# A change to a kernel

A Trainium2 kernel in raw Bass. Each change is traced through the code before it is run; then its result is given, and at the end why.

## The inputs

From the reference program:

~~~python
D_MODEL = 1024
BATCH = 1
SEQ = 256
DEPTH = 1
GRID_W = 64
N_MEM = 256
EPS = 1e-6
ATT_HEADS = 8
ATT_KV_HEADS = 2
ATT_HEAD_DIM = 64
ATT_WIDTH = ATT_HEADS * ATT_HEAD_DIM
KV_WIDTH = ATT_KV_HEADS * ATT_HEAD_DIM
ROPE_THETA = 10000.0
Q_BLOCK = 128
SGU_GROUPS = 4
SGU_WIDTH = 512
SGU_GROUP_CH = SGU_WIDTH // SGU_GROUPS
SGU_CHUNK = 128
IN_COLS = ATT_WIDTH + 2 * KV_WIDTH + 2 * SGU_WIDTH + 2 * D_MODEL
X_HEADS = 4
X_HEAD_DIM = 128
X_WIDTH = X_HEADS * X_HEAD_DIM
N_GROUPS = 4
EXPERTS_PER_GROUP = 4
N_EXPERTS = N_GROUPS * EXPERTS_PER_GROUP
TOP_K = 2
D_EXPERT = 512
DEPTH_2 = 2
N_MIXERS = 4
HEADS_PER_GROUP = 4
GROUP_WIDTH = D_MODEL // N_MIXERS
HD = GROUP_WIDTH // HEADS_PER_GROUP
MIX_WIDTH = N_MIXERS * GROUP_WIDTH
NSA_HEADS = HEADS_PER_GROUP
NSA_CMP_LEN = 32
NSA_CMP_STRIDE = 16
NSA_CMP_HIDDEN = 4 * HD
NSA_SEL_LEN = 64
NSA_TOPK = 16
NSA_WINDOW = 512
DIFF_HEADS = HEADS_PER_GROUP
DIFF_QK_DIM = HD // 2
DIFF_V_DIM = HD
GLA_HEADS = HEADS_PER_GROUP
HG_DK = HD
def setup_inputs(seed=0):
    out = dict(first_inputs(seed))
    for name, value in second_inputs(seed + 1).items():
        if name != "x":
            out[name + "_2"] = value
    return out
def setup_inputs(seed=0):
    import zlib
    import numpy as np
    out = dict(_drawn_inputs(seed))
    spreads = {}
    factors = {'nsa_qk_gain_2': 3.591,
     'diff_qk_gain_2': 3.562,
     'gla_norm_2': 2.947,
     'hgrn_norm_2': 3.634,
     'ple_norm_2': 19.249,
     'diff_lambda_2': 2.776,
     'diff_norm_2': 4.055}
    for name, (base, spread) in spreads.items():
        noise = np.random.default_rng([zlib.crc32(name.encode()), seed]).standard_normal(out[name].shape)
        drawn = base * np.exp(spread * noise) if base else spread * noise
        out[name] = __import__('jax').numpy.asarray(drawn.astype(out[name].dtype))
    for name, factor in factors.items():
        out[name] = (out[name] * factor).astype(out[name].dtype)
    return out
~~~

## The kernel

This version passes the check below. Parts that the changes do not touch are left out, as marked.

~~~python
from contextlib import ExitStack, contextmanager
import math
import numpy as np
import concourse.bass as bass
from concourse import mybir
F32 = mybir.dt.float32
F32R = mybir.dt.float32r
ALU = mybir.AluOpType
ACT = mybir.ActivationFunctionType
AXX = mybir.AxisListType.X
P = 128
SEQ = 256
# ... lines 13 to 27 left out
MH = 4
# ... lines 29 to 83 left out
class Signal:
    def __init__(self, sem):
        self.sem, self.total, self.base = sem, 0, 0
    def inc(self, ins, by=1):
        ins.then_inc(self.sem, by)
        self.total += by
        return ins
    def at(self, k):
        return self.base + k
# ... lines 93 to 107 left out
def build(nc, ctx, A, consts_dram, const_cols, out):
# ... lines 109 to 122 left out
    def stage():
        for s in signals.values():
            s.base = s.total
# ... lines 126 to 140 left out
    psum = ctx.enter_context(nc.psum_tensor("psum", [P, 8 * BANK], F32))
    def bank(b, n=1):
# ... lines 143 to 183 left out
    class Experts:
        def __init__(self, gate, up, down, n_experts, n_chunks):
            self.gate, self.up, self.down, self.E, self.C = gate, up, down, n_experts, n_chunks
            self.steps = n_experts * n_chunks
            self.n0 = ws.count
# ... lines 189 to 191 left out
            ws.count = self.n0 - 4 + 12 * self.steps
# ... lines 193 to 199 left out
        def number(self, k, i, cur=True):
            if not cur:
                k -= 8
            return (self.n0 + k, 0) if isinstance(i, int) and i == 0 else (self.n0 - 4 + k, i)
# ... lines 204 to 247 left out
                    N_EXP2, FF_STEPS)
        stream_matrix(A["ple_w_proj_2"][i])
        stream_matrix(A["ple_w_gate_2"][i])
    RAW, FINE = ws.RAW, ws.FINE
    params_loaded = S("params_loaded")
    arrived = [ctx.enter_context(nc.semaphore(f"piece_in_raw_slot{s}")) for s in range(RAW)]
    hi_ready, lo_ready, used = (ctx.enter_context(nc.semaphore(n)) for n in
                                ("piece_hi_ready", "piece_lo_ready", "pieces_used"))
    def count_after(num, off=1):
        return num[1] * 12 + (num[0] + off)
    def raw_view(buf, slots, num, a, width):
        w = buf[:, num[0] % slots, :].rearrange("p (a n) -> p a n", a=a)
        return w if width * a == 1024 else w[:, :, 0:width]
    def then_registers(e):
        e.sem_inc(passed_waits, 1)
    def load_piece(sp, num, src, a, width):
        if not (isinstance(num[1], int) and num[0] + 12 * num[1] < RAW):
            sp.wait_ge(lo_ready, count_after(num, 1 - RAW))
            if not isinstance(num[1], int):
                then_registers(sp)
        sp.dma_start(raw_view(ring, RAW, num, a, width), src).then_inc(arrived[num[0] % RAW], 16)
    def make_hi(e, num, a=2, width=FF):
        e.wait_ge(arrived[num[0] % RAW], num[1] * 16 + 16 * (num[0] // RAW + 1))
        if not (isinstance(num[1], int) and num[0] + 12 * num[1] < FINE):
            e.wait_ge(used, count_after(num, 1 - FINE))
        sc.activation(raw_view(ring_hi, FINE, num, a, width), raw_view(ring, RAW, num, a, width), ACT.Copy) \
            .then_inc(hi_ready, 1)
    def make_lo(e, num, a=2, width=FF):
        e.wait_ge(hi_ready, count_after(num))
        v.tensor_tensor(raw_view(ring_lo, FINE, num, a, width), raw_view(ring, RAW, num, a, width),
                        raw_view(ring_hi, FINE, num, a, width).bitcast(F32), ALU.subtract).then_inc(lo_ready, 1)
    def make_his(e, pcs):
        for p in pcs:
            make_hi(e, (p.n, 0), p.a, p.width)
    def make_los(e, pcs):
        for p in pcs:
            make_lo(e, (p.n, 0), p.a, p.width)
    def not_early(pcs):
        return [p for p in pcs if not p.early]
    def three_passes(out_, lhsT, rhs, start, stop):
        pe.matmul(out_, lhsT[0], rhs[0], start=start, stop=False)
        pe.matmul(out_, lhsT[0], rhs[1], start=False, stop=False)
        return pe.matmul(out_, lhsT[1], rhs[0], start=False, stop=stop)
    passed_waits = ctx.enter_context(nc.semaphore("passed_waits"))
    to_load, to_take = list(ws.items), list(ws.items)
    taken = [0]
    def take(n):
        got = [to_take.pop(0) for _ in range(n)]
        taken[0] = got[-1].n + 1
        return got
    def take_early():
        got = [p for p in to_take[:ws.AHEAD] if isinstance(p, Piece)]
        for p in got:
            p.early = True
            taken[0] = p.n + 1
        return got
    def issue_loads(sp):
        while to_load and isinstance(to_load[0], Piece) and to_load[0].n + 1 - RAW <= taken[0]:
            p = to_load.pop(0)
            load_piece(sp, (p.n, 0), p.src, p.a, p.width)
    def sync_stage(block):
        @block.sync
        def _(sp):
            issue_loads(sp)
    def transposes(jobs, width, dst, scale=None):
        done, free_v, free_s = S("transposed"), S("bank_copied_dve"), S("bank_copied_act")
        split = isinstance(dst, tuple)
        groups = [list(range(i, min(i + 4, len(jobs)))) for i in range(0, len(jobs), 4)]
        assert len(groups) <= 8
        with stage() as block:
            sync_stage(block)
            @block.tensor
            def _(e):
                for g, group in enumerate(groups):
                    for m, n in enumerate(group):
                        last = pe.transpose(psum[0:width, g * BANK + m * P:g * BANK + (m + 1) * P], jobs[n], ident)
                    done.inc(last)
            def source(g, n0, a, b):
                return psum[0:width, g * BANK + a - n0:g * BANK + b - n0]
            def parts(group):
# ... lines 328 to 338 stand in the diff
                            if k is None:
                                last = v.tensor_tensor(dst[1][:, a:b], source(g, n0, a, b), hi, ALU.subtract)
                            else:
                                last = v.scalar_tensor_tensor(out=dst[1][:, a:b], in0=source(g, n0, a, b), scalar=k,
                                                              in1=hi, op0=ALU.mult, op1=ALU.subtract)
                        free_v.inc(last)
                    elif g % 2 == 0:
                        e.wait_ge(done.sem, done.at(g + 1))
                        free_v.inc(v.tensor_copy(dst[:, n0:todo[-1][1]], source(g, n0, n0, todo[-1][1])))
            @block.scalar
            def _(e):
                for g, group in enumerate(groups):
# ... lines 351 to 356 stand in the diff
                        last = sc.activation(to[:, a:b], source(g, n0, a, b), ACT.Copy, scale=1.0 if k is None else k)
                    free_s.inc(last)
    def row_rms(block, src, rinv, junk, ss, rms):
        sq, rms_done = S("squares_summed"), S("rms_done")
        @block.scalar
        def _(e):
            for h in range(HALVES):
                sq.inc(sc.activation(junk[:, h, :], src[:, h, :], ACT.Square, accum_out=ss[:, h:h + 1]))
            e.wait_ge(sq.sem, sq.at(HALVES))
            rms_done.inc(sc.activation(rms, ss, ACT.Sqrt, scale=1.0 / D, bias=eps))
    def flat(pair):
        return tuple(t[:].rearrange("p k n -> p (k n)") for t in pair)
    def normed_T(src, gain, dst, xn=None):
        with ExitStack() as st:
            if xn is None:
                xn = tmp(st, "xn", [P, HALVES, D])
            ss, rms, rinv = (tmp(st, n, [P, HALVES]) for n in ("ss", "rms", "rinv"))
            dve = S("dve_chain")
            with stage() as block:
                sync_stage(block)
                row_rms(block, src, rinv, xn, ss[:], rms[:])
                rms_done = S("rms_done")
                @block.vector
                def _(e):
                    e.wait_ge(rms_done.sem, rms_done.at(1))
                    dve.inc(v.reciprocal(rinv[:], rms[:]))
                    e.wait_ge(dve.sem, dve.total)
                    for h in range(HALVES):
                        dve.inc(v.tensor_scalar(xn[:, h, :], src[:, h, :], rinv[:, h:h + 1], None, ALU.mult))
            transposes([xn[:, h, k * P:(k + 1) * P] for k in range(KT) for h in range(HALVES)], P,
                       flat(dst), scale=gain[:])
    def product(lhsT, kt, cols, copy_to=None, add_to=None):
        chunks = [(c, min(FF, cols - c)) for c in range(0, cols, FF)]
        per = kt // 2
        got = take(per * len(chunks))
        of_chunk = [got[n * per:(n + 1) * per] for n in range(len(chunks))]
        to_split = [not_early(c) for c in of_chunk] + [take_early()]
        free_v, free_s = S("bank_copied_dve"), S("bank_copied_act")
        with stage() as block:
            sync_stage(block)
            @block.tensor
            def _(e):
                for n, (c, width) in enumerate(chunks):
                    if n >= 4:
                        e.wait_ge(free_v.sem, free_v.at(n - 3))
                        if add_to is None:
                            e.wait_ge(free_s.sem, free_s.at(n - 3))
                    for q, p in enumerate(of_chunk[n]):
                        e.wait_ge(lo_ready, p.n + 1)
                        w = [raw_view(r, FINE, (p.n, 0), 2, width) for r in (ring_hi, ring_lo)]
                        for a in range(2):
                            k = 2 * q + a
                            for h in range(HALVES):
                                last = three_passes(bank((2 * n + h) % 8)[:, 0:width],
                                                    [x_[:, k, h * P:(h + 1) * P] for x_ in lhsT], [w_[:, a, :] for w_ in w],
                                                    k == 0, k == kt - 1)
                        last.then_inc(used, 1)
            @block.vector
            def _(e):
                make_los(e, to_split[0])
                for n, (c, width) in enumerate(chunks):
                    make_los(e, to_split[n + 1])
                    e.wait_ge(used, of_chunk[n][-1].n + 1)
                    if add_to is None:
                        free_v.inc(v.tensor_copy(copy_to[:, 0, c:c + width], bank(2 * n % 8)[:, 0:width]))
                    else:
                        for h in range(HALVES):
                            to = add_to[:, h, c:c + width]
                            last = v.tensor_tensor(to, to, bank((2 * n + h) % 8)[:, 0:width], ALU.add)
                        free_v.inc(last)
            @block.scalar
            def _(e):
                make_his(e, to_split[0])
                for n, (c, width) in enumerate(chunks):
                    make_his(e, to_split[n + 1])
                    if add_to is None:
                        e.wait_ge(used, of_chunk[n][-1].n + 1)
                        free_s.inc(sc.activation(copy_to[:, 1, c:c + width], bank((2 * n + 1) % 8)[:, 0:width], ACT.Copy))
    def product_T(rhsT, dst):
        got = take(KT // 2)
        to_split = not_early(got) + take_early()
        copied = S("bank_copied_dve")
        with stage() as block:
            sync_stage(block)
            @block.tensor
            def _(e):
                for q, p in enumerate(got):
# ... lines 444 to 455 left out
            def _(e):
                make_los(e, to_split)
                e.wait_ge(used, got[-1].n + 1)
                copied.inc(v.tensor_copy(dst[:], psum[:, 0:4 * BANK].rearrange("p (j n) -> p j n", j=4)[:, :, 0:SEQ]))
    def last_bc(ap, n):
        return ap.unsqueeze(len(ap.shape)).to_broadcast([*ap.shape, n])
    def row_bc(ap, groups):
        for _ in groups:
            ap = ap.unsqueeze(1)
        return ap.to_broadcast([P, *groups, ap.shape[-1]])
    def group_norms(items):
        dve, act, sums, roots = S("dve_chain"), S("act_chain"), S("group_sums"), S("group_roots")
        with ExitStack() as st:
# ... lines 469 to 472 left out
            with stage() as block:
                sync_stage(block)
                @block.vector
                def _(e):
                    for (src, _, _, _), q in zip(items, sq):
                        dve.inc(v.tensor_tensor(q[:], src, src, ALU.mult))
                    e.wait_ge(dve.sem, dve.total)
                    for q, s_ in zip(sq, ss):
                        sums.inc(v.tensor_reduce(s_[:], q[:], AXX, ALU.add))
                    for i, (src, dst, gain, d) in enumerate(items):
                        e.wait_ge(roots.sem, roots.at(i + 1))
                        dve.inc(v.reciprocal(ss[i][:], rt[i][:]))
                        e.wait_ge(dve.sem, dve.total)
                        dve.inc(v.tensor_tensor(dst, src, last_bc(ss[i][:], d), ALU.mult))
                        e.wait_ge(dve.sem, dve.total)
                        dve.inc(v.tensor_tensor(dst, dst, row_bc(gain, [HALVES, n[i]]), ALU.mult))
                @block.scalar
                def _(e):
                    for i, (_, _, _, d) in enumerate(items):
                        e.wait_ge(sums.sem, sums.at(i + 1))
                        roots.inc(sc.activation(rt[i][:], ss[i][:], ACT.Sqrt, scale=1.0 / d, bias=eps))
    def attend(jobs, scale):
# ... lines 495 to 499 left out
        for j in jobs:
            j["nh"], j["tiles"], j["rows"] = len(j["heads"]), (j["keys"] + P - 1) // P, min(P, j["keys"])
            total = j["nh"] * j["tiles"]
            j["groups"] = [(a, min(a + 4, total)) for a in range(0, total, 4)]
            n_kept += "keep" in j
            j["kept"], j["pT0"] = n_kept, n_pT
            n_pT += len(j["groups"])
            n_pT_s += len(j["groups"]) == 2
            j["pT_s"] = n_pT_s
        with ExitStack() as st:
# ... lines 510 to 523 left out
            with stage() as block:
                sync_stage(block)
                @block.tensor
                def _(e):
                    def score(m):
# ... lines 529 to 533 left out
                        for h, (qT, kT, _) in enumerate(j["heads"]):
# ... lines 535 to 538 left out
                    for m in range(len(jobs)):
# ... lines 540 to 544 left out
                        for a, b in j["groups"]:
# ... lines 546 to 551 left out
                        if len(j["groups"]) == 2:
                            e.wait_ge(pT_s.sem, pT_s.at(j["pT_s"]))
                        for h, (_, _, vals) in enumerate(j["heads"]):
# ... lines 555 to 559 left out
                def _(e):
                    step = make_step(e)
                    def shift(m):
# ... lines 563 to 567 left out
                        if "mask" in j:
                            step(v.scalar_tensor_tensor(out=E, in0=s_, scalar=scale, in1=row_bc(j["mask"], [j["nh"]]),
                                                        op0=ALU.mult, op1=ALU.add))
                        else:
                            step(v.tensor_scalar(E, s_, scale, None, ALU.mult))
# ... lines 573 to 576 left out
                    for m in range(len(jobs)):
# ... lines 578 to 582 left out
                        a, b = j["groups"][0]
# ... lines 584 to 588 left out
                        if len(j["groups"]) == 2:
# ... lines 590 to 592 left out
                        if j.get("accumulate"):
                            O = O_[m % 2][:, 0:j["nh"] * j["dv"]].rearrange("p (h k) -> p h k", h=j["nh"])
                            step(v.tensor_tensor(O, o_, last_bc(ri, j["dv"]), ALU.mult))
                            step(v.tensor_tensor(j["dst"], j["dst"], O, ALU.add))
                        else:
                            step(v.tensor_tensor(j["dst"], o_, last_bc(ri, j["dv"]), ALU.mult))
                @block.scalar
                def _(e):
# ... lines 601 to 612 left out
                    for m in range(len(jobs)):
                        j, E, s_, PT, t_, o_ = views(m)
                        if len(j["groups"]) == 2:
                            a, b = j["groups"][1]
# ... lines 617 to 619 left out
    def dense_experts(group, combine, tag):
# ... lines 621 to 625 left out
        def programs(st):
# ... lines 627 to 629 left out
            def tensor(e):
                def body(i, cur, prev, done):
                    if cur:
                        for part, to in enumerate((G, U)):
# ... lines 634 to 663 left out
            def scalar(e):
                def body(i, cur, prev, done):
# ... lines 666 to 681 left out
                    if i is None:
                        make_his(e, group.next)
                group.iterations(e, body)
            def vector(e):
# ... lines 686 to 691 left out
                def body(i, cur, prev, done):
# ... lines 693 to 695 left out
                    if prev:
# ... lines 697 to 700 left out
                        v.tensor_tensor(h_lo[:], s_g[:], h_hi[:].bitcast(F32), ALU.subtract).then_inc(hid.sem, 1)
                    if one and ((prev and not prev[2]) or done == 0):
                        add_outputs(0)
                        e.wait_ge(y_out.sem, group.steps + y_out.at(0) if i is None else i + y_out.at(-1))
# ... lines 705 to 716 left out
                    if i is None:
# ... lines 718 to 722 left out
    def experts_sync(block, group):
        @block.sync
        def _(sp):
            issue_loads(sp)
            assert to_load.pop(0) is group
            def body(i, cur, prev, done):
# ... lines 729 to 733 left out
    def take_group():
        first = [to_take.pop(0) for _ in range(8)]
        group = to_take.pop(0)
        group.early = sum(p.early for p in first)
        for _ in range(4):
            last = to_take.pop(0)
        taken[0] = last.n + 1
        group.next = take_early()
# ... lines 742 to 756 left out
    def sparse_experts(group, xn, gain, tag):
# ... lines 758 to 765 left out
        end = group.n0 + 12 * group.steps
        def gathers(cur):
            return cur and cur[3] and not (C > 1 and isinstance(cur[0], int) and cur[0] == E - 1)
        def used_before(i):
            return end if i is None else count_after(group.number(0, i), 0)
        def programs(st):
# ... lines 772 to 779 left out
            def first_gather():
                d, g, c, h, l = (S(n) for n in ("first_dispatch", "first_gathered", "first_scaled", "first_hi", "first_lo"))
                with stage() as block:
# ... lines 783 to 788 left out
                    def _(e):
# ... lines 790 to 793 left out
                        l.inc(v.tensor_tensor(xg_lo[:], xg[:], xg_hi[:].bitcast(F32), ALU.subtract))
# ... lines 795 to 798 left out
            def tensor(e):
# ... lines 800 to 809 left out
                def body(i, cur, prev, done):
# ... lines 811 to 821 left out
                    if done is not None:
                        e.wait_ge(ret_p, done + 2)
# ... lines 824 to 828 left out
                    if done is not None:
                        e.wait_ge(ret_ok, done + 2)
                        e.wait_ge(y_ok, done + 2)
                        for h in range(HALVES):
                            for c in range(2):
                                to = bank((5 if h == 0 else 3) + c)
                                for m, y in enumerate((y_hi, y_lo)):
# ... lines 836 to 838 left out
                    if cur:
                        gate_or_up(1, range(2, 4), i)
                        if gathers(cur):
# ... lines 842 to 844 left out
                            elif done is not None:
                                e.wait_ge(added, done * 2 + 3)
                            gather_rows(xn, disp).then_inc(gathered, 1)
                    if prev:
                        e.wait_ge(hT_lo, i)
                        if done is not None:
                            e.wait_ge(added, done * 2 + 4)
# ... lines 852 to 861 left out
            def scalar(e):
                def body(i, cur, prev, done):
# ... lines 864 to 866 left out
                    if done is not None:
# ... lines 868 to 879 left out
                    if done is not None:
                        e.wait_ge(ret_t, done + 2)
# ... lines 882 to 889 left out
                    if i is None:
                        make_his(e, group.next)
                group.iterations(e, body)
            def vector(e):
                def body(i, cur, prev, done):
                    if done is not None:
                        make_dispatch(ret, done).then_inc(ret_p, 1)
# ... lines 897 to 899 left out
                    if done is not None:
                        e.wait_ge(y_hi_ok, done + 2)
                        v.tensor_tensor(y_lo[:], Y, y_hi[:].bitcast(F32), ALU.subtract).then_inc(y_ok, 1)
# ... lines 903 to 908 left out
                    if prev:
                        e.wait_ge(hT_hi, i)
                        v.tensor_tensor(h_lo[:].rearrange("p j s -> p (j s)"), bank(2),
                                        h_hi[:].rearrange("p j s -> p (j s)").bitcast(F32), ALU.subtract).then_inc(hT_lo, 1)
                        for k in (8, 9):
                            make_lo(e, group.number(k, i, cur), 1, 1024)
                    if done is not None:
                        col = slice(done + 1, done + 2) if isinstance(done, int) else bass.ds(done + 1, 1)
                        for h in range(HALVES):
                            e.wait_ge(scattered, done * 2 + 3 + h)
# ... lines 919 to 922 left out
                            e.wait_ge(added, done * 2 + 3 + h)
# ... lines 924 to 930 left out
                    if gathers(cur):
# ... lines 932 to 934 left out
                        v.tensor_tensor(xg_lo[:], xg[:], xg_hi[:].bitcast(F32), ALU.subtract).then_inc(xg_ok, 1)
                    if i is None:
# ... lines 937 to 945 left out
        group = take_group()
# ... lines 947 to 970 left out
    def all_tokens_experts(combine):
        group = take_group()
# ... lines 973 to 980 left out
        for s in counted:
            s.total += group.steps
    def route(jobs, finish):
        done = S("router_ready")
        with stage() as block:
            sync_stage(block)
            @block.tensor
            def _(e):
                for w, c, n in jobs:
                    for h in range(HALVES):
                        for k in range(KT):
                            for m, part in enumerate(xT):
                                last = pe.matmul(bank(h)[:, c:c + n], part[:, k, h * P:(h + 1) * P].bitcast(F32),
                                                 w[:, k, :], start=(k == 0 and m == 0), stop=(k == KT - 1 and m == 1))
                done.inc(last)
            finish(block, done)
    logits_psum = psum[:, 0:HALVES * BANK].rearrange("p (h c) -> p h c", h=HALVES)
    def make_step(e):
        dve = S("dve_chain")
        def step(ins, sig=dve):
            sig.inc(ins)
            e.wait_ge(sig.sem, sig.total)
# ... lines 1003 to 1010 left out
    def top_two_weights(e, step, scores, n, out_w, out_mask, t, other=None):
# ... lines 1012 to 1017 left out
        step(v.tensor_tensor(best2, best2, best1, ALU.subtract), diff_ready)
# ... lines 1019 to 1022 left out
        if other is not None:
# ... lines 1024 to 1028 left out
    def hybrid_mixers(layer, L2):
# ... lines 1030 to 1051 left out
        with stage() as block:
            @block.sync
            def _(sp):
                for dst, src in loads:
                    params_loaded.inc(sp.dma_start(dst[:], src), 16)
                params_loaded.inc(sp.dma_start(pos[:], A["nsa_cmp_pos_2"][layer]), 16)
                issue_loads(sp)
                sp.wait_ge(params_loaded.sem, params_loaded.total)
        normed_T(x, g_attn2[layer], xT)
        product(xT, KT, IN2_COLS, copy_to=u)
        def uc(name, lo=0, width=None):
            a, w = IN2[name]
            return u[:, :, a + lo:a + (w if width is None else lo + width)]
        def heads_of(ap, d):
            return ap.rearrange("p h (n d) -> p h n d", d=d)
        with ExitStack() as st:
# ... lines 1068 to 1106 left out
            with stage() as block:
                sync_stage(block)
                @block.vector
                def _(e):
# ... lines 1111 to 1118 left out
                    ready.inc(v.tensor_tensor(blocks_split[1][:], blocks[:], blocks_split[0][:].bitcast(F32), ALU.subtract))
# ... lines 1120 to 1137 left out
                def _(e):
# ... lines 1139 to 1145 left out
                    root.inc(sc.activation(crt[:], css[:], ACT.Sqrt, scale=1.0 / HD, bias=eps[0:N_CMP, :]))
                @block.tensor
                def _(e):
                    e.wait_ge(ready.sem, ready.at(3))
                    for q, p in enumerate(got):
# ... lines 1151 to 1172 left out
            for h in range(HALVES):
                dst = mix[:, h, 0:MH * HD].rearrange("p (n d) -> p n d", d=HD)
# ... lines 1175 to 1177 left out
                jobs.append(dict(heads=[(q, ckT[:], [ckv[:, 1, :]]) for q in qs], keys=N_CMP, dv=HD, dst=dst,
                                 weight=weight(0), mask=const("cmp_add")[:, h * N_CMP:(h + 1) * N_CMP],
                                 keep=const("cmp_mul")[:, h * N_CMP:(h + 1) * N_CMP]))
                for b, keys, vals in ((1, MH, "vs"), (2, MH + 1, "vw")):
                    n = (h + 1) * P
                    jobs.append(dict(heads=[(q, qT[:, keys, 0:n], [uc(vals)[:, k, :] for k in range(h + 1)]) for q in qs],
                                     keys=n, dv=HD, dst=dst, weight=weight(b), accumulate=True,
                                     mask=const("causal")[:, h * SEQ:h * SEQ + n]))
            attend(jobs, HD ** -0.5)
        with ExitStack() as st:
# ... lines 1188 to 1192 left out
            for src, dst in ((dq, dqT), (dk, dkT)):
                transposes([src[:, h, n, :] for n in range(n2) for h in range(HALVES)], DIFF_QK,
                           dst[:].rearrange("p n t -> p (n t)"))
            prod, dots = tmp(st, "lam_prod", [P, 2, DIFF_QK]), tmp(st, "lam_dots", [P, 2])
            dots_ready, exp_ready = S("group_sums"), S("exp_ready")
            with stage() as block:
                sync_stage(block)
                @block.vector
                def _(e):
# ... lines 1202 to 1206 left out
                    step(v.tensor_tensor(lam[:, 0:1], dots[:, 1:2], dots[:, 0:1], ALU.subtract))
# ... lines 1208 to 1216 left out
            attend([dict(heads=[(dqT[:, n, h * P:(h + 1) * P], dkT[:, n, 0:(h + 1) * P],
                                 [uc("dv", (n // 2) * HD, HD)[:, k, :] for k in range(h + 1)]) for n in range(n0, n0 + 4)],
                         keys=(h + 1) * P, dv=HD, dst=o8[:, h, n0:n0 + 4, :], weight=weight,
                         mask=const("causal")[:, h * SEQ:h * SEQ + (h + 1) * P])
                    for h in range(HALVES) for n0 in (0, 4)], DIFF_QK ** -0.5)
# ... lines 1222 to 1232 left out
        def linear_attention(q, k, log_g, vals, groups, dk, dst):
            nh = P // dk
            with ExitStack() as st:
# ... lines 1236 to 1242 left out
                for g in range(groups):
# ... lines 1244 to 1281 left out
                    with stage() as block:
                        sync_stage(block)
                        @block.tensor
                        def _(e):
# ... lines 1286 to 1298 left out
                            for m, (h, n) in enumerate(jobs):
# ... lines 1300 to 1304 left out
                                for s, l in enumerate(in_half):
# ... lines 1306 to 1315 left out
                        def _(e):
                            def take_out(m):
                                h, n = jobs[m]
                                e.wait_ge(o.sem, o.at(m + 1))
                                taken_o.inc(v.tensor_copy(dst[:, h, g * nh + n, :], bank(6 + m % 2)[:, 0:HD]))
                            for m, (h, n) in enumerate(jobs):
# ... lines 1322 to 1327 left out
                                e.wait_ge(masked.sem, masked.total)
                                sums.inc(v.tensor_reduce(summed[:, m % 2, :], pairs[:].rearrange("p l t -> p t l"),
                                                         AXX, ALU.add))
                                e.wait_ge(sums.sem, sums.total)
# ... lines 1332 to 1335 left out
                        def _(e):
                            for m, (h, n) in enumerate(jobs):
# ... lines 1338 to 1342 left out
        def gated_output(o, gain, gate_name, dst):
            sig, dve = S("gates_ready"), S("dve_chain")
            with ExitStack() as st:
                sg = tmp(st, "sg", [P, HALVES, MH * HD])
                group_norms([(o[:], heads_of(dst, HD), gain[:], HD)])
                with stage() as block:
# ... lines 1349 to 1353 left out
                    def _(e):
                        e.wait_ge(sig.sem, sig.at(1))
                        dve.inc(v.tensor_tensor(dst, dst, sg[:], ALU.mult))
        with ExitStack() as st:
# ... lines 1358 to 1361 left out
            with stage() as block:
# ... lines 1363 to 1380 left out
                def _(e):
                    act = S("act_chain")
                    e.wait_ge(abs_ready.sem, abs_ready.at(1))
                    act.inc(sc.activation(ab[:], ab[:], ACT.Exp, scale=-1.0))
                    e.wait_ge(act.sem, act.total)
                    log_ready.inc(sc.activation(ab[:], ab[:], ACT.Ln, scale=1.0, bias=const("all_ones")[:, 0:1]))
# ... lines 1387 to 1389 left out
        with ExitStack() as st:
# ... lines 1391 to 1395 left out
            with stage() as block:
                sync_stage(block)
                @block.scalar
                def _(e):
# ... lines 1400 to 1403 left out
                    sig.inc(sc.activation(k1[:], uc("rf"), ACT.Sigmoid, scale=-1.0))
# ... lines 1405 to 1407 left out
                def _(e):
                    step = make_step(e)
                    if layer:
                        step(v.tensor_tensor(top[:], hg_logits[:, 0, :], hg_logits[:, 1, :], ALU.max))
                        step(v.tensor_tensor(ex[:], hg_logits[:], row_bc(top[:], [LAYERS]), ALU.subtract), lb_ready)
# ... lines 1413 to 1432 left out
    with stage() as block:
        @block.sync
        def _(sp):
            for n, (dst, src) in enumerate(small):
                (params_loaded if n < 3 else rest_loaded).inc(sp.dma_start(dst, src), 16)
            issue_loads(sp)
            sp.wait_ge(params_loaded.sem, params_loaded.total)
# ... lines 1440 to 1473 left out
    with ExitStack() as L1:
# ... lines 1475 to 1477 left out
        def zc(name, lo=0, width=None):
            a, w = IN1[name]
            return z[:, :, a + lo:a + (w if width is None else lo + width)]
        y_att = tmp(L1, "y_att", [P, HALVES, D])
        with ExitStack() as st:
            qn, kn = (zc(n).rearrange("p h (n d) -> p h n d", d=HD) for n in ("q", "k"))
            with stage() as block:
                @block.sync
                def _(sp):
                    sp.wait_ge(rest_loaded.sem, rest_loaded.total)
# ... lines 1488 to 1492 left out
            with stage() as block:
                sync_stage(block)
                @block.vector
                def _(e):
                    step = make_step(e)
                    for src, dst, nh in ((qn, qr, ATT_HEADS), (kn, kr, ATT_KV)):
                        for h in range(HALVES):
                            x0, x1 = (src[:, h, :, :].rearrange("p n (d two) -> p n d two", two=2)[:, :, :, i] for i in range(2))
                            o0, o1 = (dst[:, h, :, :].rearrange("p n (d two) -> p n d two", two=2)[:, :, :, i] for i in range(2))
# ... lines 1502 to 1505 left out
                            step(v.tensor_tensor(o0, t1[:, 0:nh, :], t2[:, 0:nh, :], ALU.subtract))
# ... lines 1507 to 1516 left out
            attend([dict(heads=[(qT[:, n, h * P:(h + 1) * P], kT[:, g, :],
                                 [zc("v", g * HD, HD)[:, k, :] for k in range(HALVES)]) for n in range(4 * g, 4 * g + 4)],
                         keys=SEQ, dv=HD, dst=att[:, h, 4 * g:4 * g + 4, :])
# ... lines 1520 to 1526 left out
        with ExitStack() as st:
# ... lines 1528 to 1535 left out
            with stage() as block:
                @block.sync
                def _(sp):
                    for dst, src in ((sgu_ln_g[:], A["sgu_ln_g"][0].partition_broadcast(P)),
                                     (sgu_ln_b[:], A["sgu_ln_b"][0].partition_broadcast(P)),
                                     (w_sT[:], A["w_s"][0].rearrange("g q p -> q g p"))):
                        params_loaded.inc(sp.dma_start(dst, src), 16)
                    issue_loads(sp)
                @block.scalar
                def _(e):
# ... lines 1546 to 1548 left out
                    root.inc(sc.activation(rt[:], var[:], ACT.Sqrt, scale=1.0 / SGU_W, bias=eps))
                @block.vector
                def _(e):
# ... lines 1552 to 1555 left out
                    step(v.tensor_tensor(vn[:], vn[:], last_bc(mean[:], SGU_W), ALU.subtract))
# ... lines 1557 to 1605 left out
    with ExitStack() as st:
        mem = tmp(st, "mem", [P, HALVES, D])
        memT = tmp_split(st, "memT", [P, KT, SEQ])
        with stage() as block:
            @block.sync
            def _(sp):
                params_loaded.inc(sp.dma_start(mem[:], A["mem"][0].rearrange("(h p) d -> p h d", p=P)), 16)
                issue_loads(sp)
                sp.wait_ge(params_loaded.sem, params_loaded.total)
# ... lines 1615 to 1622 left out
        attend([dict(heads=[(cqT[:, n, h * P:(h + 1) * P], ckT[:, n, :],
                             [cv[:, k, n * X_HD:(n + 1) * X_HD] for k in range(HALVES)]) for n in range(n0, n0 + 2)],
                     keys=SEQ, dv=X_HD, dst=catt[:, h, n0:n0 + 2, :])
                for h in range(HALVES) for n0 in (0, 2)], X_HD ** -0.5)
# ... lines 1627 to 1633 left out
    with ExitStack() as st:
# ... lines 1635 to 1642 left out
        def finish(block, done):
# ... lines 1644 to 1646 left out
            def _(e):
                step = make_step(e)
                e.wait_ge(done.sem, done.at(1))
# ... lines 1650 to 1652 left out
                step(v.tensor_tensor(ge[:], gl[:], last_bc(gbest[:], N_GROUPS), ALU.subtract), gshift)
# ... lines 1654 to 1693 left out
    for layer in range(LAYERS):
# ... lines 1695 to 1703 left out
        else:
            with ExitStack() as st:
# ... lines 1706 to 1709 left out
                def finish(block, done):
                    diff_ready, diff_exp = S("top_two_difference"), S("top_two_exp")
                    @block.vector
                    def _(e):
                        step = make_step(e)
                        e.wait_ge(done.sem, done.at(1))
# ... lines 1716 to 1724 left out
        with ExitStack() as st:
            pr = tmp(st, "pr", [P, HALVES, PLE])
            with stage() as block:
                @block.sync
                def _(sp):
                    params_loaded.inc(sp.dma_start(pr[:], A["p_2"][layer, 0].rearrange("(h p) d -> p h d", p=P)), 16)
                    issue_loads(sp)
                    sp.wait_ge(params_loaded.sem, params_loaded.total)
# ... lines 1733 to 1752 left out
    with stage() as block:
        @block.sync
        def _(sp):
            stored.inc(sp.dma_start(out[0].rearrange("(h p) d -> p h d", p=P), x[:]), 16)
            sp.wait_ge(stored.sem, stored.total)
# ... lines 1758 to 1766 left out
def kernel(**inputs):
# ... lines 1768 to 1773 left out
    for name in _INS:
# ... lines 1775 to 1777 left out
        elif name == "nsa_cmp_pos_2":
            a = a.reshape(LAYERS, 2, CMP_LEN // 2, 2, HD).transpose(0, 3, 4, 1, 2).reshape(LAYERS, P, 2, CMP_LEN // 2)
        elif name in _LAST_TWO_SWAPPED:
# ... lines 1781 to 1791 left out
~~~

## The check

Each version is built for the chip and then run in the instruction-level simulator with its race detector on. The run must end, and the outputs must be finite and agree with the reference within bounds. A version can fail by a data race, a semaphore race, a deadlock, NaN or inf, wrong values, a read of memory that it has not written, or a refusal by the build. The simulator fills memory that was never written with NaN and refuses most reads of bytes that still belong to an earlier tile.

## Change 1, to the kernel above

~~~diff
--- before.py
+++ after.py
@@ -328,11 +328,21 @@
                 n0, n1 = group[0] * P, (group[-1] + 1) * P
                 return n0, [(n0, n1, None)] if scale is None else \
                     [(a, a + 2 * P, scale[:, a // (2 * P):a // (2 * P) + 1]) for a in range(n0, n1, 2 * P)]
+            def by_vector(g, todo):
+                return split and scale is not None and g > 0 and len(todo) > 1
             @block.vector
             def _(e):
                 for g, group in enumerate(groups):
                     n0, todo = parts(group)
                     if split:
+                        if by_vector(g, todo):
+                            e.wait_ge(done.sem, done.at(g + 1))
+                            a, b, k = todo.pop()
+                            free_v.inc(v.tensor_scalar(dst[0][:, a:b], source(g, n0, a, b), k, None, ALU.mult))
+                            e.wait_ge(free_v.sem, free_v.total)
+                            free_v.inc(v.scalar_tensor_tensor(
+                                out=dst[1][:, a:b], in0=source(g, n0, a, b), scalar=k,
+                                in1=dst[0][:, a:b].bitcast(F32), op0=ALU.mult, op1=ALU.subtract))
                         e.wait_ge(free_s.sem, free_s.at(g + 1))
                         for a, b, k in todo:
                             hi = dst[0][:, a:b].bitcast(F32)
@@ -351,6 +361,8 @@
                     if not split and g % 2 == 0:
                         continue
                     n0, todo = parts(group)
+                    if by_vector(g, todo):
+                        todo.pop()
                     e.wait_ge(done.sem, done.at(g + 1))
                     for a, b, k in todo:
                         to = dst[0] if split else dst
~~~

### Trace

1. The diff, in order.
- Helper `by_vector(g, todo)`: true for a split, scaled transpose, `g > 0`, with more than one part.
- Vector hunk: waits `done`, pops the last part, writes `dst[0][:, a:b]` with `tensor_scalar` from PSUM bank g, waits `free_v`, then writes `dst[1][:, a:b]`. It adds two `free_v` increments per such group.
- Scalar hunk: pops the same last part, so ScalarE writes one part of `dst[0]` instead of two.

2. Which calls reach it? `normed_T` passes 16 jobs (KT = 8, two halves) with `flat(dst)` and a gain. The groups are 4, covering columns 0-511, 512-1023, 1024-1535 and 1536-2047. For g = 1, `parts` gives (512,768,scale[:,2:3]) and (768,1024,scale[:,3:4]). For g = 3 the popped part is (1792,2048,scale[:,7:8]). Each engine calls `parts(group)` afresh, so one pop does not shorten the other engine's list. g = 0 remains whole on ScalarE. Callers without a scale get one part and keep the old path.

3. Is every byte of `dst[0]` written once? At g = 1 ScalarE writes 512-767 and VectorE 768-1023; at g = 3, 1536-1791 and 1792-2047. The ranges are disjoint and complete. `source` for the popped part at g = 1 is psum columns BANK+256 to BANK+512, which PE has written before `done.at(2)`. The added VectorE wait names exactly that value.

4. Can the low half read a stale high half? VectorE writes high, increments `free_v`, then runs `e.wait_ge(free_v.sem, free_v.total)`. The Trainium skill's Vector engine page says that pipeline drain alone does not protect a same-engine read after write, and that a semaphore does. The wait is on the cumulative total including this increment, so it cannot pass early. That hazard closes.

5. Do the extra increments disturb a count? Through this stage `free_v` goes 1 at g = 0, then 4, 7, 10: three per later group. The transpose's PE never waits on it, since there are at most 8 groups. `product` uses `free_v.at(n - 3)`, relative to `base`, and `stage()` sets `s.base = s.total`, with `Signal.inc` adding every increment. Base therefore moves by 10 instead of 4. No count is off.

6. Is the ScalarE signal still per group? After the pop one part remains, so `last` is bound and `free_s.inc(last)` gives 1 to 4. VectorE's `free_s.at(g + 1)` then covers the remaining part, whose high half ScalarE wrote. Its loop after the pop has one entry, so it does not repeat the new low half. Nothing in this chain waits backwards from ScalarE to VectorE; no cycle exists.

7. Operand legality: `tensor_scalar(..., k, None, ALU.mult)` has the form used on `rinv` in `normed_T`. It has one PSUM tensor input and a [P,1] scalar. The following instruction has one PSUM tensor and one SBUF tensor, as in the old low path. `dst[0]` is read through `.bitcast(F32)`, and VectorE already writes its pair `dst[1]`; the allocation lines are left out. Both new operations multiply the same fp32 source by k, so low subtracts the high value actually stored. Precision is retained.

8. Can two engines read one bank together? At g = 1 ScalarE reads bank 1 columns 0-255 after `done.at(2)`, and VectorE reads columns 256-511 after the same value. `free_s.at(1)`, waited at g = 0, orders only bank 0's ScalarE reads. Nothing orders the two bank 1 reads. The Trainium skill's PSUM page says simultaneous reads of one bank and quadrant by these two engines raise a collision and corrupt data, even at disjoint columns. This exposure is new: formerly VectorE waited for `free_s.at(g + 1)` first.

9. How likely is overlap in time? VectorE enters g = 1 only after two 256-column low operations, about (120+256)/0.96 = 392 ns each, 784 ns in all. ScalarE's single part is roughly (172+256)/1.2 = 357 ns plus scalar-operand cost. If PE is ahead, ScalarE leaves bank 1 before VectorE arrives. Later VectorE groups have three operations against ScalarE's one, so the lag grows. Slow PE delivery narrows the margin at g = 1, since both wait on `done`. By bytes the accesses are read against read, with no value conflict.

10. Weighing: values, counts and bytes close. The riskiest access is VectorE's new read of bank g; `g > 0` and the queue lag keep it behind ScalarE, but no semaphore does. The forecast is a pass, with a bank conflict as the main alternative.

Verdict before the run: it passes the check (chance of passing: 66 in 100).

### Result

The version failed with a data race.

~~~text
PsumBankConflict: PSUM bank conflict (core 0): DVE READ(psum) and the earlier Activation READ(psum) both use PSUM bank 1, partitions 0-31, and nothing orders them: the earlier instruction is Activation instruction #6 and engine DVE is only synchronized with Activation instructions through #5.
Prior Instruction I-178 : ACT Activation wait:S[transposed]>=2 out=[dt.float32r@xT_hi_set+512:[[2048, 128], [1, 256]]] in=[dt.float32@psum_set+512:[[4096, 128], [1, 256]], 0, dt.float32@c_g_mix_set+2:[[8, 128], [1, 1]], 0] func=ActivationFunctionType.Copy  update:S[bank_copied_act]++1
Current Instruction I-155 : DVE TensorScalarPtr wait:S[transposed]>=2 out=[dt.float32r@xT_hi_set+768:[[2048, 128], [1, 256]]] in=[dt.float32@psum_set+768:[[4096, 128], [1, 256]], dt.float32@c_g_mix_set+3:[[8, 128], [1, 1]]] op0=AluOpType.mult reverse0=False op1=AluOpType.bypass reverse1=False apply_transpose=False is_tensor_scalar_addr=False is_scalar_tensor_tensor=False is_tensor_tensor_scan=False negate_second_output=False  update:S[bank_copied_dve]++1
~~~

## Trying a fix

Step 8 found this fault. `Activation instruction #6` is ScalarE's group 1 read, `psum_set+512`; VectorE's new `tensor_scalar` reads `psum_set+768`, synchronized only through #5. Waiting for `free_s.at(g + 1)` before that read mends groups 1, 2 and 3 together.

~~~diff
--- before.py
+++ after.py
@@ -337,5 +337,5 @@
                     if split:
                         if by_vector(g, todo):
-                            e.wait_ge(done.sem, done.at(g + 1))
+                            e.wait_ge(free_s.sem, free_s.at(g + 1))
                             a, b, k = todo.pop()
                             free_v.inc(v.tensor_scalar(dst[0][:, a:b], source(g, n0, a, b), k, None, ALU.mult))
~~~

`free_s.at(g + 1)` comes from ScalarE's only remaining read of bank g, which itself follows `done.at(g + 1)`, so PE's writes stay covered. ScalarE never waits on `free_v` here, so no cycle forms, and no count changes. VectorE still produces the popped high part. The later identical wait is redundant. The remaining risk is a fault hidden behind the first, such as the values of VectorE's high part; it looks small. Chance of passing: 91 in 100.

The patched version passed the check.

The run confirms that the earlier `free_s` wait orders both engines' reads of a bank, and shows no second fault; the patched version was not run on a chip. It cures the conflict and keeps VectorE's high part. It gives up the overlap of the two engines inside one bank. No other printed place needs mending: the unsplit path gives each bank to one engine by the parity of `g`.

## Why change 1 failed

The message and the Trainium skill's PSUM page give the deciding rule: ScalarE and VectorE must not access one bank and quadrant at once, reads included, and disjoint columns do not help. Before the change, `e.wait_ge(free_s.sem, free_s.at(g + 1))` stood ahead of VectorE's first access to every bank of a split transpose.

A chip would be harmed whenever the reads overlap: the page reports PSUM_COLLISION and wrong data. The failing version was not run on a chip either.

The trace in hindsight. Step 8 reached the failing pair: "Nothing orders the two bank 1 reads." Step 9 then set it aside with an estimate of 784 ns against 357 ns, and step 10 forecast a pass because "`g > 0` and the queue lag keep it behind ScalarE". The test `g > 0` only leaves bank 0 on the old path, and a lag is no ordering.

The estimate also fails on its own terms. Both engines wait for `done.at(2)`; if PE delivers group 1 after both have finished group 0, they start together. Step 9 mentioned a slow PE but called it only a narrower margin.

"By bytes the accesses are read against read, with no value conflict" holds for the bytes alone and is no defence: the PSUM page cited in step 8 says colliding reads mostly return wrong data. The position of the `free_s` wait, below the new read, decided the case before the run. The increment totals in step 5 (1, 4, 7, 10) recount correctly, and the patched version keeps them.

To carry over. When two of TensorE, ScalarE and VectorE access one PSUM bank and quadrant, find the semaphore waits, or the draining barrier between them, that order each access of the one engine against each access of the other, reads at disjoint columns included; estimated durations do not count as order.
